# A change to a kernel

A Trainium2 kernel in raw Bass. Each change is traced through the code before it is run; then its result is given, and at the end why.

## The inputs

From the reference program:

~~~python
D_MODEL = 1024
BATCH = 1
SEQ = 256
DEPTH = 1
SSM_EXPAND = 2
SSM_D_INNER = SSM_EXPAND * D_MODEL
SSM_HEAD_DIM = 64
SSM_HEADS = SSM_D_INNER // SSM_HEAD_DIM
SSM_GROUPS = 4
SSM_HPG = SSM_HEADS // SSM_GROUPS
SSM_STATE = 128
SSM_CONV = 4
SSM_CHUNK = 128
SSM_CONV_DIM = SSM_D_INNER + 2 * SSM_GROUPS * SSM_STATE
NSA_HEADS = 16
NSA_HEAD_DIM = 64
NSA_WIDTH = NSA_HEADS * NSA_HEAD_DIM
NSA_KV_GROUPS = 2
NSA_HPG = NSA_HEADS // NSA_KV_GROUPS
NSA_KV_WIDTH = NSA_KV_GROUPS * NSA_HEAD_DIM
CMP_BLOCK = 32
CMP_STRIDE = 16
CMP_HIDDEN = 256
SEL_BLOCK = 64
SEL_TOPK = 4
WINDOW = 512
NSA_QBLOCK = 64
ROPE_THETA = 10000.0
MOE_GROUPS = 4
EXPERTS_PER_GROUP = 8
N_EXPERTS = MOE_GROUPS * EXPERTS_PER_GROUP
EXPERT_TOPK = 2
EXPERT_HIDDEN = 256
NORM_EPS = 1e-6
IN_SIZES = (SSM_D_INNER, SSM_CONV_DIM, SSM_HEADS, NSA_WIDTH, NSA_KV_WIDTH, NSA_KV_WIDTH, NSA_KV_WIDTH, NSA_KV_WIDTH, NSA_KV_WIDTH, NSA_KV_WIDTH, 3 * NSA_HEADS, D_MODEL, D_MODEL)
DEPTH_2 = 2
GRID_W = 64
def setup_inputs(seed=0):
    out = dict(first_inputs(seed))
    for name, value in second_inputs(seed + 1).items():
        if name != "x":
            out[name + "_2"] = value
    return out
def setup_inputs(seed=0):
    import zlib
    import numpy as np
    out = dict(_drawn_inputs(seed))
    spreads = {}
    factors = {'cmp_pe_k': 8.0,
     'cmp_pe_v': 8.0,
     'b_router_group': 5.32,
     'b_router_expert': 4.677,
     'norm1_g_2': 8.0,
     'norm2_g_2': 6.491,
     'ffn_conv_b_2': 7.038,
     'gqa_q_norm_g_2': 8.0,
     'gqa_k_norm_g_2': 8.0,
     'mla_q_norm_g_2': 8.0,
     'mla_kv_norm_g_2': 8.0,
     'final_norm_g_2': 2.785}
    for name, (base, spread) in spreads.items():
        noise = np.random.default_rng([zlib.crc32(name.encode()), seed]).standard_normal(out[name].shape)
        drawn = base * np.exp(spread * noise) if base else spread * noise
        out[name] = jnp.asarray(drawn.astype(out[name].dtype))
    for name, factor in factors.items():
        out[name] = (out[name] * factor).astype(out[name].dtype)
    return out
~~~

## The kernel

This version passes the check below. Parts that the changes do not touch are left out, as marked.

~~~python
import math
from contextlib import ExitStack
import numpy as np
import concourse.bass as bass
from concourse import mybir
F32 = mybir.dt.float32
I32 = mybir.dt.int32
ACT = mybir.ActivationFunctionType
ALU = mybir.AluOpType
AX = mybir.AxisListType
ds = bass.ds
P = 128
D = 1024
KD = D // P
T = 256
# ... lines 16 to 19 left out
GRP, HPG, HD, ST, CONV = 4, 8, 64, 128, 4
HEADS = GRP * HPG
DIN = HEADS * HD
CONV_DIM = DIN + 2 * GRP * ST
NH, NKV, DH = 16, 2, 64
# ... lines 25 to 34 left out
KVG = 4
QL, KVL, RD, ND = 384, 256, 32, 64
QK = ND + RD
FFN = 2816
FB = FFN // P
# ... lines 40 to 42 left out
SLOTW = 4096
NSLOT = 6
# ... lines 45 to 58 left out
VO, _o = {}, 0
for _n, _r in VECS:
    VO[_n] = _o
    _o += _r
# ... lines 63 to 69 stand in the diff
    "mla": (2, 3072), "mlah": (8, 1088), "mlao": (4, 2048),
}
TWO_PI = (6.28125, 0.0019350051879882812,
# ... lines 73 to 79 stand in the diff
        self.branches, self.w, self.gate, self.output = branches, w, gate, output
def pack(w, *cols):
    w = np.concatenate([w[:, a:b] for a, b in cols], axis=1) if cols else w
    k, n = w.shape
    return w.reshape(k // P, P, n).transpose(1, 0, 2).reshape(P, -1)
# ... lines 85 to 122 left out
    gc, gs = axial(64)
# ... lines 124 to 137 left out
def build(nc, dr):
    with ExitStack() as ctx:
        def sb(name, shape, dt=F32):
            return ctx.enter_context(nc.sbuf_tensor(name, shape, dt))
        def sem(name):
            return ctx.enter_context(nc.semaphore(name))
        banks = ctx.enter_context(nc.psum_tensor("bank", [P, 8, 512], F32))
        bank = [banks[:, i, :] for i in range(8)]
        consts = sb("consts", [P, CW])
        cols = sb("cols", [P, VR])
# ... lines 148 to 154 stand in the diff
        ncos = sb("ncos", [P, T])
# ... lines 156 to 163 stand in the diff
            o, w = CO[name]
            return consts[0:rows, o:o + w]
        def col(name, i=0):
            return cols[:, VO[name] + i:VO[name] + i + 1] if isinstance(i, int) else cols[:, ds(i + VO[name], 1)]
        def slot(s, w=SLOTW):
# ... lines 169 to 174 stand in the diff
            def __call__(self, *shape):
# ... lines 176 to 185 left out
        setup_landed = sem("setup_landed")
# ... lines 187 to 199 stand in the diff
            ssm_exp ssm_M ssm_yd ssm_yoff ssm_yo ssm_y ssm_sq ssm_ss ssm_std
# ... lines 201 to 226 left out
        ynorm = pl(DIN // P, T)
# ... lines 228 to 233 stand in the diff
        b_tok, cb = bcb[:, 0:P], bcb[:, P:3 * P].rearrange("p (c t) -> p c t", c=2)
# ... lines 235 to 254 left out
        o_t = pl(KD, T)
# ... lines 256 to 282 left out
        firsts, after, limit, spread = pl(2), pl(1), pl(1), pl(1)
# ... lines 284 to 321 left out
        def since(i, first):
            return not isinstance(i, int) or i >= first
        def upto(i, end):
            return not isinstance(i, int) or i < end
        block = ctx.enter_context(nc.Block())
        @block.sync
        def _(sp):
            used = [0] * NSLOT
            def stream(trips, plan):
                per = {sl: sum(e[1] == sl for e in plan) for _, sl, _ in plan}
                def body(i):
                    for x, (name, sl, chunk) in enumerate(plan):
                        before = sum(e[1] == sl for e in plan[:x])
                        sp.wait_ge(slot_free[sl], i * per[sl] + (used[sl] + before + 1))
                        sp.dma_start(slot(sl, STREAMS[name][1]), dr[name][bass.ts(chunk(i), P), :]) \
                            .then_inc(slot_landed[sl], 16)
                if trips > 1:
                    with sp.Fori(0, trips) as i:
                        body(i)
                else:
                    body(0)
                for _, sl, _ in plan:
                    used[sl] += trips
# ... lines 345 to 349 left out
            sp.dma_start(resid[:, :, 0:T], dr["xt"].rearrange("p (k t) -> p k t", k=KD)).then_inc(setup_landed, 16)
            def c4(q):
                return lambda i: i * 4 + q
            def c2(q):
                return lambda i: i * 2 + q
            def c1(i):
# ... lines 356 to 382 stand in the diff
            def load_down(i, e):
                sp.dma_start(w_down(i % 4), dr["edn"][bass.ts(e, P), :]).then_inc(dn_landed[i % 4], 16)
            sp.wait_ge(slot_free[1], used[1] + 1)
            load_gate_up(1, 1)
            sp.wait_ge(slot_free[2], used[2] + 1)
# ... lines 388 to 397 left out
            for i in range(2, ITEMS):
# ... lines 399 to 404 left out
                if i >= 4:
                    sp.wait_ge(s["moe_y"], i - 3)
                    load_down(i, expert[i])
            sp.wait_ge(over_landed, 32 * ITEMS)
            sp.dma_start(ys, rows_dram[0:NPOS, :].rearrange("(j p) d -> p j d", p=P)).then_inc(s["moe_back"], 16)
            sp.wait_ge(phase, 3 * MOE_PHASE)
# ... lines 411 to 429 stand in the diff
                    stream(4, [("mlah", 2, c2(0)), ("mlah", 3, c2(1))])
# ... lines 431 to 433 left out
            sp.wait_ge(phase, 3 * LAST_PHASE)
            sp.dma_start(dr["out"].rearrange("p (k t) -> p k t", k=KD), resid[:, :, 0:T]).then_inc(s["stored"], 16)
            sp.wait_ge(s["stored"], 16)
        @block.tensor
        def _(pe):
# ... lines 439 to 444 left out
            def end_phase():
                pe.drain().then_inc(phase, 1)
                ended[0] += 1
                pe.wait_ge(phase, 3 * ended[0])
            def landed(sl, i=0):
                pe.wait_ge(slot_landed[sl], (i + used[sl] + 1) * 16)
            def free(*slots):
                for sl in slots:
                    pe.drain().then_inc(slot_free[sl], 1)
            def taken(trips, *slots):
                for sl in slots:
                    used[sl] += trips
            def dot(out, lhs, rhs, k):
# ... lines 458 to 468 stand in the diff
            def ada_cols(out, c, buf, ncol):
                pe.wait_ge(s["ada_rows"], c + 1)
                for x in range(4):
                    last = mm(out[:, 2 * x:2 * x + ncol], row_buf[:, buf, x * P:(x + 1) * P], C("fold")[:, 0:ncol],
                              start=True, stop=True)
                last.then_inc(s["ada_cols"], 1)
# ... lines 475 to 488 left out
            def gemm(trips, slots, per, kb, rhs, w):
                q4 = len(slots) * per
                with pe.Fori(0, trips) as i:
                    for c, sl in enumerate(slots):
# ... lines 493 to 499 left out
                            last.then_inc(s["gemm_mm"], 1)
# ... lines 501 to 507 stand in the diff
                        if gsl != sl:
# ... lines 509 to 529 stand in the diff
                for p in range(N + 3):
                    if p < N:
# ... lines 532 to 534 left out
                        pairs[p].scores(bank[x], bank[x + 1]).then_inc(s["att_S"], 1)
# ... lines 536 to 552 left out
            pe.wait_ge(setup_landed, 16 * SETUP_DMAS)
# ... lines 554 to 556 left out
            last.then_inc(s["vec_turned"], 1)
# ... lines 558 to 564 stand in the diff
            taken(1, 0, 1, 2, 3)
            pe.wait_ge(rest_landed, 16 * REST_DMAS)
# ... lines 567 to 671 left out
            mm(bank[4][:, 2 * HEADS:3 * HEADS], ones, ssm_small[:, 0, :], start=True, stop=True).then_inc(s["dt_pe"], 1)
# ... lines 673 to 676 left out
            group(GRP - 1, True)
# ... lines 678 to 687 stand in the diff
            landed(2)
# ... lines 689 to 717 left out
# ... lines 718 to 723 stand in the diff
                last = dot(bank[4][0:NCMP, 320 + g * DH:320 + (g + 1) * DH],
# ... lines 725 to 736 left out
            def queries(j):
# ... lines 738 to 740 left out
                for u in range(2):
# ... lines 742 to 753 stand in the diff
# ... lines 754 to 758 left out
# ... lines 759 to 765 stand in the diff
                w = P * (qt + 1)
                def scores(*out):
                    for e in range(2):
                        rows = slice(64 * e, 64 * e + 64)
# ... lines 770 to 786 left out
# ... lines 787 to 793 stand in the diff
# ... lines 794 to 873 left out
# ... lines 874 to 897 stand in the diff
                                pe.wait_ge(s["q_std"], c - 1)
                            mm(bank[3][:, :], C("halves"), gq_sq[:, (b - 1) % 3, :], start=True, stop=True).then_inc(s["q_ss"], 1)
                        if since(c, 2):
                            x, xg = (b - 2) % 3, g if b == 2 else g - 1
                            pe.wait_ge(s["q_normed"], c - 1)
# ... lines 903 to 927 stand in the diff
# ... lines 928 to 1016 left out
                with pe.Fori(0, FB // 2) as i:
                    for q in range(2):
                        landed(2 + q, i)
                        pe.wait_ge(s["ffn_ev"], i * 2 + (n["ffn_ev"] + q + 1))
                        for x in range(2):
                            dot(bank[2 * q + x][:, 0:w], lambda k: slot(2 + q)[:, (2 * k + x) * P:(2 * k + x + 1) * P],
# ... lines 1023 to 1028 stand in the diff
                    return act[:, k, 0:w]
# ... lines 1030 to 1034 left out
        def _(act_e):
# ... lines 1036 to 1039 left out
            def end_phase():
                act_e.drain().then_inc(phase, 1)
                ended[0] += 1
                act_e.wait_ge(phase, 3 * ended[0])
# ... lines 1044 to 1065 left out
            def gated_out():
                with act_e.Fori(0, 2) as i:
                    for m in range(4):
                        act_e.wait_ge(s["out_mm"], i * 4 + (n["out_mm"] + m + 1))
                        act_e.wait_ge(s["out_ev"], i * 4 + (n["out_mm"] + m + 1))
                        fn(out_sig[:, m, :], bank[m][:, T:T2], ACT.Sigmoid).then_inc(s["out_sig"], 1)
                n["out_mm"] += 8
            def attention(pairs, done):
                N = len(pairs)
                for p in range(N + 2):
# ... lines 1076 to 1086 left out
                    if p >= 2:
# ... lines 1088 to 1092 left out
                        fn(probs_t[t % 2][:, :, 0:w], banks[:, 4:6, 0:w], ACT.Copy).then_inc(s["att_PT"], 1)
            act_e.wait_ge(s["vec_turned"], 1)
            for v in range(VT):
                r = min(P, VR - v * P)
# ... lines 1097 to 1105 stand in the diff
            fn(nsin[:, :], ang, ACT.Sin)
            fn(ncos[:, :], tmp_rope, ACT.Sin).then_inc(s["rope_sin"], 1)
            act_e.wait_ge(s["ada_ready"], 1)
            shifted(T, 0, 0)
            act_e.wait_ge(s["dt_pe"], 1)
            fn(gates, bank[5][:, 0:160].rearrange("p (c n) -> p c n", c=2)[:, :, HEADS:80], ACT.Sigmoid).then_inc(s["gates_ready"], 1)
# ... lines 1112 to 1130 left out
            def group(g, last_group):
# ... lines 1132 to 1164 left out
                for b in range(2):
                    act_e.wait_ge(s["ssm_z"], g * 2 + (b + 1))
                    last = fn(zs[:, 2 * b:2 * b + 2, :], bank[7 - b][:, :], ACT.Silu)
# ... lines 1168 to 1173 stand in the diff
            group(GRP - 1, True)
            act_e.wait_ge(s["ssm_y"], GRP)
# ... lines 1176 to 1256 left out
            for l in range(2):
                norm(T2, 0, 1 + l, updated=l == 1)
                if l == 0:
# ... lines 1260 to 1263 left out
                    def block_step(b, g):
                        c = g * 3 + b
                        if upto(g, KVG):
                            act_e.wait_ge(s["q_mm"], c + 5)
                            fn(gq_sq[:, b, :], bank[b][:, :], ACT.Square).then_inc(s["q_sq"], 1)
                        if since(c, 1):
                            x = (b - 1) % 3
                            act_e.wait_ge(s["q_ss"], c)
                            if x < 2:
                                last = fn(gq_std[:, x, :], bank[3][:, :], ACT.Sqrt, bias=C("eps64"))
                            else:
                                last = fn(gq_std[:, x, :], bank[3][:, :], ACT.Sqrt, scale=1.0 / DH, bias=C("eps"))
# ... lines 1276 to 1282 stand in the diff
                    end_phase()
# ... lines 1284 to 1317 left out
                with act_e.Fori(0, FB // 2) as i:
                    for q in range(2):
# ... lines 1320 to 1328 left out
                        fn(g, g, ACT.Silu).then_inc(s["ffn_silu"], 1)
                n["ffn_ev"] += FB
            norm(T)
# ... lines 1332 to 1338 stand in the diff
            nc.gpsimd.memset(xs[:, :, NPOS:NPOS + CAP], 0.0).then_inc(s["moe_zeroed"], 1)
# ... lines 1340 to 1358 left out
        def _(ve):
# ... lines 1360 to 1366 left out
            def end_phase():
                ve.drain().then_inc(phase, 1)
                ended[0] += 1
                ve.wait_ge(phase, 3 * ended[0])
            def ada_copy(b, c, buf):
                ve.wait_ge(s["ada_mm"], c + 1)
                V.tensor_copy(row_buf[:, buf, :], bank[b][:, :]).then_inc(s["ada_rows"], 1)
            def ada_bias(layer, src, chunks, first, ncol, bias):
                src = src.rearrange("p (n c) -> p n c", c=2)[:, :, 0:ncol]
# ... lines 1376 to 1381 stand in the diff
                                           cols[:, gain:gain + KD], ALU.add, ALU.mult)
                ve.drain()
            def norm(w, gain, out, shifted):
# ... lines 1385 to 1387 left out
                for k in range(KD):
                    for part in range(w // T):
                        a, b = part * T, (part + 1) * T
                        last = V.scalar_tensor_tensor(out[:, k, a:b], resid[:, k, a:b], gain(part)[:, k:k + 1],
# ... lines 1392 to 1401 stand in the diff
                            V.tensor_tensor(dst, bank[m][:, 0:T], out_sig[:, m, :], ALU.mult).then_inc(s["out_ev"], 1)
                        else:
# ... lines 1404 to 1411 stand in the diff
                    for m in range(per_trip):
# ... lines 1413 to 1543 left out
            def group(g, last_group):
# ... lines 1545 to 1561 left out
                def decayed(u):
                    ve.wait_ge(s["ssm_exp"], g * 4 + (u + 1))
                    m = mexp[:, u % 2, :].rearrange("p (h t) -> p h t", h=4)
                    V.tensor_tensor(m, m, cb[:, u // 2, :].unsqueeze(1).to_broadcast([P, 4, P]), ALU.mult) \
# ... lines 1566 to 1571 stand in the diff
                decayed(3)
# ... lines 1573 to 1582 left out
# ... lines 1583 to 1588 stand in the diff
# ... lines 1589 to 1593 left out
# ... lines 1594 to 1601 stand in the diff
# ... lines 1602 to 1610 left out
            for x, name in enumerate(("cmp_pe_k", "cmp_pe_v")):
                pe_cols = cols[:, VO[name]:VO[name] + 16]
                for g in range(NKV):
                    src = bank[5 + x][:, g * T:(g + 1) * T].rearrange("p (c j) -> p j c", j=STRIDE)
                    for h in range(2):
                        rows = slice(64 * h, 64 * h + 64)
                        for late in range(2):
                            V.tensor_tensor(blk[x][rows, 8 * late:8 * late + 8, g * NCMP:(g + 1) * NCMP],
# ... lines 1619 to 1624 stand in the diff
# ... lines 1625 to 1627 left out
            for j in range(4):
                for b in range(3):
                    for u in range(2):
                        V.tensor_copy(gsel[:, j, 8 * b + 4 * u:8 * b + 4 * u + 4].rearrange("p (h q) -> p h q", h=2),
# ... lines 1632 to 1646 stand in the diff
                if since(j, 1):
# ... lines 1648 to 1675 left out
# ... lines 1676 to 1682 stand in the diff
# ... lines 1683 to 1831 left out
# ... lines 1832 to 1837 stand in the diff
                if l == 0:
                    def block_step(b, g):
                        c = g * 3 + b
                        if since(c, 1) and upto(c - 1, 3 * KVG):
                            x, xg = (b - 1) % 3, g if b >= 1 else g - 1
                            ve.wait_ge(s["q_std"], c)
                            V.reciprocal(gq_std[:, x, :], gq_std[:, x, :])
                            ve.drain()
                            gain = VO["gqa_q_norm_g_2"] if x < 2 else VO["gqa_k_norm_g_2"]
                            V.scalar_tensor_tensor(gqa_block(x, xg), bank[x][:, :], cols[:, gain:gain + 1], gq_std[:, x, :],
                                                   ALU.mult, ALU.mult)
                            ve.drain().then_inc(s["q_normed"], 1)
                        if since(c, 2):
                            x, xg = (b - 2) % 3, g if b == 2 else g - 1
                            block = gqa_block(x, xg)[:, 0:T]
                            V.tensor_tensor(gq_cos, block, C("gcos"), ALU.mult)
                            ve.wait_ge(s["q_rot"], c + (4 - 1))
                            V.tensor_tensor(gq_sin, bank[4][:, 0:T], C("gsin"), ALU.mult)
# ... lines 1856 to 1869 stand in the diff
                        block_step(b, KVG)
# ... lines 1871 to 1921 left out
                with ve.Fori(0, FB // 2) as i:
                    for q in range(2):
# ... lines 1924 to 1933 left out
                            ve.drain() if tap == 0 else ve.drain().then_inc(s["ffn_taps"], 1)
# ... lines 1935 to 1941 stand in the diff
def kernel(**inputs):
# ... lines 1943 to 1945 left out
    def rows(a):
        return np.broadcast_to(a, (P,) + a.shape)
    w_in, up, down, ada2 = x["w_in"][0], x["ffn_w_up_2"], x["ffn_w_down_2"], x["ada_w_2"]
    vec = dict(x)
    vec["d_skip"] = np.repeat(x["d_skip"], HD)
    for name in ("gqa_q_norm_g_2", "gqa_k_norm_g_2"):
# ... lines 1952 to 1957 stand in the diff
    o_b, o_c = O_XBC + DIN, O_XBC + DIN + GRP * ST
# ... lines 1959 to 1965 stand in the diff
        "wso": [pack(x["w_ssm_out"][0], c) for c in n256],
# ... lines 1967 to 1970 left out
        "nga": [np.concatenate([pack(x["w_nsa_out"][0], c), pack(w_in, span(O_GA, i, 256))], axis=1)
                for i, c in enumerate(n256)],
# ... lines 1973 to 1979 stand in the diff
        "up": [pack(up[i // FB], span(0, i % FB, P), span(FFN, i % FB, P)) for i in range(2 * FB)],
# ... lines 1981 to 1985 left out
    arrays = {name: np.concatenate(c, axis=0) for name, c in chunks.items()}
# ... lines 1987 to 1992 left out
    arrays["ctxt"] = pack(x["ctx_2"][0].T)
# ... lines 1994 to 1999 stand in the diff
    nc = bacc.Bacc("TRN2", target_bir_lowering=False, num_devices=1)
    sent, dr = {}, {}
    for name, a in arrays.items():
        sent[f"in_{name}"] = np.ascontiguousarray(a)
        dr[name] = nc.dram_tensor(f"in_{name}", a.shape, mybir.dt.from_np(a.dtype), kind="ExternalInput").ap()
# ... lines 2005 to 2008 left out
~~~

## The check

Each version is built for the chip and then run in the instruction-level simulator with its race detector on. The run must end, and the outputs must be finite and agree with the reference within bounds. A version can fail by a data race, a semaphore race, a deadlock, NaN or inf, wrong values, a read of memory that it has not written, or a refusal by the build. The simulator fills memory that was never written with NaN and refuses most reads of bytes that still belong to an earlier tile. The race detector takes semaphore waits and drains, with what follows from them, as order. Queue order serves between TensorE's matmuls and transposes, except in the row-tile case below; on another engine it does not order a compute instruction's write after an earlier compute instruction's read, whatever the distance. It also counts as data races, when nothing orders them, two engines on one PSUM bank and 32-partition quadrant, reads included; two matmuls from different row tiles of one tiling mode into one bank and quadrant; and two Pool instructions in which different Q7 cores both read or both write the same 16 partitions, the cores being counted from each operand's start partition. A wait on an engine's compute instruction covers its earlier compute instructions. Most reads of SBUF or PSUM bytes last written under another tensor's name are refused, padding included.

## Change 1, to the kernel above

~~~diff
--- before.py
+++ after.py
@@ -63,7 +63,7 @@
 VR = _o
 VT = -(-VR // P)
 STREAMS = {
-    "ada": (12, 4096), "z": (4, 4096), "x": (4, 4096), "bc": (4, 2048), "wso": (4, 4096), "gs": (4, 2048),
+    "ada": (4, 4096), "adat": (8, 4096), "z": (4, 4096), "x": (4, 4096), "bc": (4, 2048), "wso": (4, 4096), "gs": (4, 2048),
     "kv": (2, 3072), "cw1": (2, 4096), "q": (4, 2048), "nga": (4, 4096), "wo": (4, 2048),
     "egu": (NE, 4096), "edn": (NE, 2048),
     "ada2": (24, 4096), "gqav": (1, 2048), "gqa": (4, 3072), "gqao": (4, 2048), "up": (2 * FB, 2048), "down": (16, FB * P),
@@ -73,7 +73,7 @@
           2 * math.pi - 6.28125 - 0.0019350051879882812)
 PI_BELOW = 3.1415925
 NSA_QUERIES, MOE_PHASE, GQA_QUERIES, MLA_LOW_RANK, MLA_QUERIES, LAST_PHASE = 4, 8, 11, 13, 14, 16
-SETUP_DMAS, REST_DMAS = 1 + VT + 2, 6
+SETUP_DMAS, REST_DMAS = 1 + VT + 2, 8
 class Pair:
     def __init__(self, scores=None, values=None, tiles=(), branches=1, w=0, gate=None, output=None):
         self.scores, self.values, self.tiles = scores, values, tiles
@@ -148,7 +148,6 @@
         resid = sb("resid", [P, KD, T2])
         hn = sb("hn", [P, KD, T2])
         ring = sb("ring", [P, NSLOT * SLOTW])
-        w_small = sb("w_small", [P, KD, HEADS + 3 * NH])
         w_route = sb("w_route", [P, KD, NG + NE])
         w_cmp2 = sb("w_cmp2", [P, 2, 192])
         rows32 = sb("rows32", [P, 3 * HEADS + NG + NE])
@@ -156,8 +155,10 @@
         nsin = sb("nsin", [P, T])
         ada = [sb(f"ada{i}", [P, 48, 2]) for i in range(3)]
         mod = [sb(f"mod{i}", [P, 2, 2, KD]) for i in range(3)]
-        csil = sb("csil", [P, 2, KD, 32])
-        ckv_rstd = sb("ckv_rstd", [P, 512])
+        csil = sb("csil", [P, KD, 32])
+        c_rows = sb("c_rows", [P, 2, D])
+        ckv_rstd = c_rows[:, 0, 0:512]
+        ada_sum = sb("ada_sum", [P, 17])
         rstd = sb("rstd", [P, 512])
         arena = sb("arena", [P, 12288])
         def C(name, rows=P):
@@ -169,6 +170,8 @@
             return ring[:, s * SLOTW:s * SLOTW + w]
         def w_down(q):
             return ring[:, 2 * SLOTW + q * SLOTW // 2:2 * SLOTW + (q + 1) * SLOTW // 2]
+        def w_gqa(g):
+            return ring[:, SLOTW + g * 3072:SLOTW + (g + 1) * 3072]
         class Place:
             def __init__(self, buf, at=0):
                 self.buf, self.at = buf, at
@@ -187,13 +190,14 @@
         rest_landed = sem("rest_landed")
         slot_landed = [sem(f"slot{i}_landed") for i in range(NSLOT)]
         slot_free = [sem(f"slot{i}_free") for i in range(NSLOT)]
+        gqa_landed = [sem(f"gqa{i}_landed") for i in range(KVG)]
         gu_landed = [sem(f"gate_up{i}_landed") for i in range(2)]
         dn_landed = [sem(f"down{i}_landed") for i in range(4)]
         over_landed = sem("rows_of_experts_landed")
         phase = sem("phase_ended")
         rows_dram = nc.dram_tensor("expert_rows", (NPOS + CAP, D), F32, kind="Internal").ap()
         names = """
-            vec_turned vec_ready csil_zeroed csil_ready ada_mm ada_rows ada_cols ada_ready
+            vec_turned vec_ready csil_zeroed csil_ready rows_ready ada_mm ada_rows ada_cols ada_ready
             sq_ready ss_ready std_ready hn_scaled hn_ready rope_reduced rope_sin
             dt_pe dt_dve dt_act group_done gsm_ready
             ssm_z ssm_zs ssm_x ssm_acc ssm_taps ssm_conv ssm_tok ssm_bcb ssm_xw ssm_E ssm_Ex ssm_state ssm_stT ssm_seg
@@ -228,6 +232,8 @@
         zs = pl(4, T)
         conv = pl(6, T)
         xdt = pl(2, 512)
+        w_small = xdt.rearrange("p a b -> p (a b)")[:, 0:KD * (HEADS + 3 * NH)].rearrange("p (k n) -> p k n", k=KD)
+        c_row = ynorm[:, 12:16, :].rearrange("p a t -> p (a t)")
         yssm = pl(4, T)
         pl = Place(spare)
         xw, bcb, state_t, e_bc, yoff = pl(512), pl(3 * P), pl(512), pl(512), pl(4, P)
@@ -356,27 +362,26 @@
                 return i
             def at(n):
                 return lambda i: n + i
-            def ada2(first):
-                return [("ada2", 1 + q, (lambda q: lambda i: i * 3 + (first + q))(q)) for q in range(3)]
             stream(1, [("ada", q, at(q)) for q in range(4)])
             sp.dma_start(rows32[:, 0:2 * HEADS], dr["ssm_rows"]).then_inc(rest_landed, 16)
             sp.dma_start(rows32[:, 3 * HEADS:], dr["route_rows"]).then_inc(rest_landed, 16)
-            sp.dma_start(w_small[:, :, :], dr["w_small"].rearrange("p (k n) -> p k n", k=KD)).then_inc(rest_landed, 16)
+            sp.dma_start(w_small, dr["w_small"].rearrange("p (k n) -> p k n", k=KD)).then_inc(rest_landed, 16)
+            sp.dma_start(c_row, dr["c_rows"][:, 0:D]).then_inc(rest_landed, 16)
+            sp.dma_start(c_rows[:, :, :], dr["c_rows"][:, D:3 * D].rearrange("p (v d) -> p v d", v=2)).then_inc(rest_landed, 16)
             sp.dma_start(w_route[:, :, :], dr["w_route"].rearrange("p (k n) -> p k n", k=KD)).then_inc(rest_landed, 16)
             sp.dma_start(w_cmp2[:, :, :], dr["w_cmp2"].rearrange("p (k n) -> p k n", k=2)).then_inc(rest_landed, 16)
             sp.dma_start(resid[:, :, T:T2], dr["ctxt"].rearrange("p (k t) -> p k t", k=KD)).then_inc(rest_landed, 16)
             stream(1, [("x", 1, at(0)), ("bc", 2, at(0))])
-            stream(GRP - 1, [("x", 1, at(1)), ("bc", 2, at(1)), ("z", 0, c1)])
-            stream(1, [("z", 0, at(GRP - 1))])
-            stream(1, [("ada", 1, at(4)), ("wso", 2, at(0)), ("gs", 3, at(0)), ("wso", 0, at(1)), ("ada", 4, at(5)),
-                       ("gs", 5, at(1)), ("ada", 1, at(6)), ("ada", 4, at(7)), ("wso", 2, at(2)), ("gs", 3, at(2)),
-                       ("ada", 1, at(8)), ("ada", 4, at(9)), ("wso", 0, at(3)), ("gs", 5, at(3)), ("ada", 1, at(10)),
-                       ("ada", 4, at(11))])
-            stream(1, [("kv", 2, at(0)), ("kv", 3, at(1)), ("cw1", 1, at(0)), ("cw1", 0, at(1))])
-            stream(4, [("q", 2, c1), ("ada2", 3, c1)])
-            stream(1, [("nga", 1, at(0)), ("nga", 2, at(1)), ("ada2", 0, at(4)), ("ada2", 3, at(5)), ("ada2", 0, at(6)),
-                       ("ada2", 3, at(7)), ("nga", 1, at(2)), ("ada2", 0, at(8)), ("ada2", 3, at(9)), ("nga", 2, at(3)),
-                       ("ada2", 0, at(10)), ("ada2", 3, at(11))])
+            stream(GRP - 1, [("x", 1, at(1)), ("adat", 3, c2(0)), ("bc", 2, at(1)), ("z", 0, c1), ("adat", 3, c2(1))])
+            stream(1, [("adat", 3, at(6)), ("z", 0, at(GRP - 1)), ("adat", 3, at(7))])
+            stream(1, [("wso", 2, at(0)), ("gs", 3, at(0)), ("wso", 0, at(1)), ("gs", 5, at(1)), ("ada2", 1, at(0)),
+                       ("ada2", 4, at(1)), ("wso", 2, at(2)), ("gs", 3, at(2)), ("ada2", 1, at(2)), ("wso", 0, at(3)),
+                       ("gs", 5, at(3)), ("ada2", 4, at(3))])
+            stream(1, [("cw1", 1, at(0)), ("kv", 2, at(0)), ("kv", 3, at(1)), ("ada2", 4, at(4)), ("ada2", 5, at(5)),
+                       ("cw1", 0, at(1)), ("ada2", 4, at(6)), ("ada2", 5, at(7))])
+            stream(4, [("q", 2, c1)])
+            stream(1, [("nga", 1, at(0)), ("ada2", 0, at(8)), ("ada2", 3, at(9)), ("nga", 2, at(1)), ("nga", 1, at(2)),
+                       ("ada2", 0, at(10)), ("nga", 2, at(3)), ("ada2", 3, at(11))])
             stream(2, [("wo", 3, c2(0)), ("wo", 0, c2(1))])
             def load_gate_up(i, e):
                 sp.dma_start(slot(i % 2), dr["egu"][bass.ts(e, P), :]).then_inc(gu_landed[i % 2], 16)
@@ -411,19 +416,35 @@
             def up_stream(l):
                 def load(j, q):
                     sp.dma_start(slot(2 + q, STREAMS["up"][1]), dr["up"][bass.ts(j, P), :]).then_inc(slot_landed[2 + q], 16)
+                def load_ada(i, sl):
+                    sp.dma_start(slot(sl), dr["ada2"][bass.ts(i, P), :]).then_inc(slot_landed[sl], 16)
                 for q in range(2):
                     sp.wait_ge(slot_free[2 + q], used[2 + q] + 1)
                     load(FB * l + q, q)
+                if l == 0:
+                    for sl in range(2):
+                        sp.wait_ge(slot_free[sl], used[sl] + 1)
+                        load_ada(12 if sl == 0 else 23, sl)
                 with sp.Fori(1, FB // 2) as i:
                     for q in range(2):
                         sp.wait_ge(s["ffn_mm"], i * 4 + (2 * FB * l + 2 * q - 2))
                         load(i * 2 + (FB * l + q), q)
+                    if l == 0:
+                        sp.wait_ge(slot_free[0], i + (used[0] + 1))
+                        load_ada(i + 12, 0)
                 for q in range(2):
                     used[2 + q] += 1
+                if l == 0:
+                    used[0] += FB // 2
+                    used[1] += 1
             for l in range(2):
                 if l == 0:
-                    stream(1, [("gqav", 1, c1)])
-                    stream(4, [("gqa", 0, c1)] + ada2(12))
+                    stream(1, [("gqav", 0, c1)])
+                    for sl in (1, 2, 3):
+                        sp.wait_ge(slot_free[sl], used[sl] + 1)
+                    for g in range(KVG):
+                        sp.dma_start(w_gqa(g), dr["gqa"][bass.ts(g, P), :]).then_inc(gqa_landed[g], 16)
+                    sp.wait_ge(s["q_mm"], 4 + 3 * KVG)
                     stream(2, [("gqao", 1, c2(0)), ("gqao", 2, c2(1))])
                 else:
                     stream(1, [("mla", 0, at(0)), ("mla", 1, at(1))])
@@ -458,11 +479,11 @@
                 for i in range(k):
                     last = mm(out, lhs(i), rhs(i), start=i == 0, stop=i == k - 1)
                 return last
-            def ada_rows(b, sl, count, which):
+            def ada_rows(b, sl, count):
                 pe.wait_ge(slot_landed[sl], count * 16)
                 for k in range(KD):
                     o = 32 * (k % 4)
-                    last = mm(bank[b][o:o + 32, :], csil[:, which, k, :], slot(sl)[:, k * 512:(k + 1) * 512],
+                    last = mm(bank[b][o:o + 32, :], csil[:, k, :], slot(sl)[:, k * 512:(k + 1) * 512],
                               start=k < 4, stop=k >= 4)
                 last.then_inc(s["ada_mm"], 1)
                 free(sl)
@@ -501,7 +522,7 @@
                         free(sl)
                 taken(trips, *slots)
                 n["gemm_mm"] += trips * q4
-            def gated_out(pairs, kb, rhs, gate_at, ada_slots, which, chunk, ready):
+            def gated_out(pairs, kb, rhs, gate_at):
                 with pe.Fori(0, 2) as i:
                     for c, (sl, gsl) in enumerate(pairs):
                         landed(sl, i)
@@ -509,21 +530,15 @@
                             landed(gsl, i)
                         for b in range(2):
                             m = c * 2 + b
-                            x = ada_slots[m]
-                            ada_rows(4 + m % 2, x, i * ada_slots.count(x) + (used[x] + ada_slots[:m].count(x) + 1), which)
                             pe.wait_ge(s["out_ev"], i * 4 + (n["out_mm"] + m + 1))
                             dot(bank[m][:, 0:T], lambda k: slot(sl)[:, (k * 2 + b) * P:(k * 2 + b + 1) * P], rhs, kb)
                             last = dot(bank[m][:, T:T2],
                                        lambda k: slot(gsl)[:, gate_at + (k * 2 + b) * P:gate_at + (k * 2 + b + 1) * P],
                                        lambda k: hn[:, k, 0:T], KD)
                             last.then_inc(s["out_mm"], 1)
-                            if m == 0:
-                                pe.wait_ge(s["ada_ready"], i + ready)
-                            ada_cols(bank[6][:, 8 * m:8 * m + 8], i * 4 + (chunk + m), m % 3, 1 + which)
                         free(*sorted({sl, gsl}))
                 for sl, gsl in pairs:
                     taken(2, *{sl, gsl})
-                taken(2, *ada_slots)
                 n["out_mm"] += 8
             def attention(pairs, per, done, outs):
                 N = len(pairs)
@@ -558,7 +573,7 @@
             pe.wait_ge(s["csil_ready"], 1)
             norm(T)
             for q in range(4):
-                ada_rows(q, q, 1, 0)
+                ada_rows(q, q, 1)
                 if q >= 1:
                     ada_cols(bank[4][:, (q - 1) * 8:q * 8], q - 1, (q - 1) % 3, 1)
             ada_cols(bank[4][:, 24:32], 3, 0, 1)
@@ -678,10 +693,12 @@
             taken(GRP, 0, 1, 2)
             pe.wait_ge(s["ssm_sq"], GRP)
             squares()
+            taken(2 * GRP, 3)
             end_phase()
             for sl in (4, 5):
                 pe.sem_inc(slot_free[sl], 1)
-            gated_out([(2, 3), (0, 5)], DIN // P, lambda k: ynorm[:, k, :], 0, (1, 4, 1, 4), 0, 4, 1)
+            gated_out([(2, 3), (0, 5)], DIN // P, lambda k: ynorm[:, k, :], 0)
+            taken(2, 1, 4)
             end_phase()
             def kvw(sl, x):
                 return lambda k: slot(sl)[:, k * 384 + x * P:k * 384 + (x + 1) * P]
@@ -718,6 +735,7 @@
             last.then_inc(s["hid_mm"], 1)
             free(1, 0)
             taken(1, 0, 1, 2, 3)
+            taken(2, 4, 5)
             pe.wait_ge(s["hid_silu"], 1)
             dot(bank[4][:, 256:256 + 2 * NCMP], lambda k: w_cmp2[:, k, 0:P], lambda k: hid[:, k, :], 2)
             for g in range(NKV):
@@ -742,12 +760,10 @@
                     last = dot(bank[0][:, u * T:(u + 1) * T], lambda k: slot(2)[:, (2 * k + u) * P:(2 * k + u + 1) * P], hx, KD)
                 last.then_inc(s["q_mm"], 1)
                 free(2)
-                ada_rows(6, 3, j + (used[3] + 1), 1)
                 if since(j, 1):
                     turn_cmp(j - 1)
                 pe.wait_ge(s["q_raw"], j + 1)
                 mm(bank[1][:, :], C("pnsa"), q_raw, start=True, stop=True).then_inc(s["q_rot"], 1)
-                ada_cols(bank[3][:, 256:264], j + 12, 0, 2)
                 pe.wait_ge(s["q_roped"], j + 1)
                 for t, (u, half, qt) in enumerate(order):
                     last = mm(bank[2 + half][:, (2 * u + qt) * NCMP:(2 * u + qt + 1) * NCMP],
@@ -759,7 +775,7 @@
             with pe.Fori(1, 4) as j:
                 queries(j)
             turn_cmp(3)
-            taken(4, 2, 3)
+            taken(4, 2)
             n["q_mm"] += 4
             end_phase()
             def nsa_pair(j, u, qt):
@@ -787,7 +803,8 @@
                 return Pair(scores, values, tiles=[x * P for x in range(2 * (qt + 1))])
             attention([nsa_pair(j, u, qt) for j in range(4) for u in range(2) for qt in range(2)], 2, 0, 0)
             end_phase()
-            gated_out([(1, 1), (2, 2)], KD, lambda k: o_t[:, k, :], 2048, (0, 3, 0, 3), 1, 16, 7)
+            gated_out([(1, 1), (2, 2)], KD, lambda k: o_t[:, k, :], 2048)
+            taken(2, 0, 3)
             end_phase()
             gemm(2, (3, 0), 2, KD, lambda k: merged[:, k, :], T)
             norm(T)
@@ -874,24 +891,22 @@
             for l in range(2):
                 norm(T2)
                 if l == 0:
-                    landed(1)
+                    landed(0)
                     for t in range(4):
                         last = dot(bank[6 + t // 2][:, (t % 2) * T:(t % 2 + 1) * T], lambda k: hn_block(k)[:, t * P:(t + 1) * P],
-                                   lambda k: slot(1)[:, k * T:(k + 1) * T], KD)
+                                   lambda k: slot(0)[:, k * T:(k + 1) * T], KD)
                     last.then_inc(s["v_mm"], 1)
-                    free(1)
-                    taken(1, 1)
+                    free(0)
+                    taken(1, 0)
                     def block_step(b, g):
                         c = g * 3 + b
                         if upto(g, KVG):
                             if b == 0:
-                                landed(0, g)
+                                pe.wait_ge(gqa_landed[g], 16)
                             if since(c, 3):
                                 pe.wait_ge(s["q_normed"], c - 2)
-                            dot(bank[b][:, :], lambda k: slot(0)[:, k * 384 + b * P:k * 384 + (b + 1) * P],
+                            dot(bank[b][:, :], lambda k: w_gqa(g)[:, k * 384 + b * P:k * 384 + (b + 1) * P],
                                 lambda k: hn[:, k, :], KD).then_inc(s["q_mm"], 1)
-                            if b == 2:
-                                free(0)
                         if since(c, 1) and upto(c - 1, 3 * KVG):
                             pe.wait_ge(s["q_sq"], c)
                             if since(c, 2):
@@ -903,25 +918,11 @@
                             if since(c, 3):
                                 pe.wait_ge(s["q_roped"], c + (4 - 2))
                             mm(bank[4][:, 0:T], C("pgqa"), gqa_block(x, xg)[:, 0:T], start=True, stop=True).then_inc(s["q_rot"], 1)
-                        if b == 0 and since(g, 1):
-                            if since(g, 2):
-                                pe.wait_ge(s["ada_ready"], g + 8)
-                            for x in range(3):
-                                ada_cols(bank[5][:, 8 * x:8 * x + 8], g * 3 + (21 + x), x, 2)
-                        if upto(g, KVG):
-                            if b == 0 and not since(g, 1):
-                                pe.wait_ge(s["v_ready"], 1)
-                            if b == 2:
-                                pe.wait_ge(s["ada_rows"], g * 3 + 25)
-                            ada_rows(6 + b % 2, 1 + b, g + (used[1 + b] + 1), 1)
-                    for b in range(3):
-                        block_step(b, 0)
-                    with pe.Fori(1, KVG) as g:
+                    for g in range(KVG):
                         for b in range(3):
                             block_step(b, g)
                     for b in range(2):
                         block_step(b, KVG)
-                    taken(4, 0, 1, 2, 3)
                     end_phase()
                     def gqa_pair(g, b, qt):
                         nk = 4 if qt < 2 else 2
@@ -1023,6 +1024,9 @@
                                 lambda k: hn_block(k)[:, 0:w], KD).then_inc(s["ffn_mm"], 1)
                 free(2, 3)
                 taken(FB // 2, 2, 3)
+                if l == 0:
+                    taken(FB // 2, 0)
+                    taken(1, 1)
                 n["ffn_ev"] += FB
                 def act_block(k):
                     pe.wait_ge(s["ffn_ev"], n["ffn_ev"] + 2 - FB + max(k + 1, FB - 1))
@@ -1097,9 +1101,7 @@
                 fn(cols[:, v * P:v * P + r], bank[v][:, 0:r], ACT.Copy)
             act_e.drain()
             act_e.wait_ge(s["csil_zeroed"], 1)
-            for x, name in enumerate(("c", "c_2", "c_ctx_2")):
-                last = fn(csil[:, (x + 1) // 2, :, max(x - 1, 0)], cols[:, VO[name]:VO[name] + KD], ACT.Silu)
-            last.then_inc(s["csil_ready"], 1)
+            fn(csil[:, :, 0], cols[:, VO["c"]:VO["c"] + KD], ACT.Silu).then_inc(s["csil_ready"], 1)
             act_e.wait_ge(setup_landed, 16 * SETUP_DMAS)
             sums(T, False)
             act_e.wait_ge(s["rope_reduced"], 1)
@@ -1168,6 +1170,9 @@
                 last.then_inc(s["ssm_zs"], 1)
             for x in range(3):
                 newest(0, x)
+            act_e.wait_ge(rest_landed, 16 * REST_DMAS)
+            fn(c_row, c_row, ACT.Silu)
+            fn(c_rows[:, :, :], c_rows[:, :, :], ACT.Silu).then_inc(s["rows_ready"], 1)
             group(0, False)
             with act_e.Fori(1, GRP - 1) as g:
                 group(g, False)
@@ -1276,7 +1281,7 @@
                             last.then_inc(s["q_std"], 1)
                     for b in range(3):
                         block_step(b, 0)
-                    with act_e.Fori(1, KVG) as g:
+                    for g in range(1, KVG):
                         for b in range(3):
                             block_step(b, g)
                     block_step(0, KVG)
@@ -1332,7 +1337,7 @@
             end_phase()
         @block.gpsimd
         def _(pool):
-            nc.gpsimd.memset(csil[:, :, :, :], 0.0).then_inc(s["csil_zeroed"], 1)
+            nc.gpsimd.memset(csil[:, :, :], 0.0).then_inc(s["csil_zeroed"], 1)
             def copy(out, src):
                 return nc.gpsimd.tensor_copy(out, src)
             pool.wait_ge(phase, 3 * (MOE_PHASE - 1))
@@ -1376,6 +1381,22 @@
                 V.tensor_tensor(ada[layer][:, ds(first * 4, chunks * 4), 0:ncol], src,
                                 cols[:, ds(first * 4 + bias, chunks * 4)].unsqueeze(2).to_broadcast([P, chunks * 4, ncol]),
                                 ALU.add).then_inc(s["ada_ready"], 1)
+            sums = [ada_sum[:, 8 * x:8 * x + 8].rearrange("p (n c) -> p n c", c=2) for x in range(2)]
+            dropped = ada_sum[:, 16:17].to_broadcast([P, D])
+            def ada_turned(sl, landings, layer, first, x, blocks, frees):
+                if landings is not None:
+                    ve.wait_ge(slot_landed[sl], landings)
+                ncol = 1 if layer == 0 else 2
+                for b in blocks:
+                    for v in range(ncol):
+                        V.scalar_tensor_tensor(dropped, slot(sl)[:, b * D:(b + 1) * D], 1.0,
+                                               c_row if layer == 0 else c_rows[:, v, :], ALU.mult, ALU.mult,
+                                               accum_out=sums[x][:, b, v:v + 1])
+                ve.drain().then_inc(slot_free[sl], 1) if frees else ve.drain()
+                m, lo = len(blocks), blocks[0]
+                bias = VO["b_ada"] if layer == 0 else VO["ada_b_2"] + 48 * (layer - 1)
+                V.tensor_tensor(ada[layer][:, ds(first + lo, m), 0:ncol], sums[x][:, lo:lo + m, 0:ncol],
+                                cols[:, ds(first + (lo + bias), m)].unsqueeze(2).to_broadcast([P, m, ncol]), ALU.add)
             def modulate(layer, which, ncol, gain):
                 for part in range(ncol):
                     V.scalar_tensor_tensor(mod[layer][:, which, part, :], ada[layer][:, 8 + 24 * which:16 + 24 * which, part], 1.0,
@@ -1392,10 +1413,12 @@
                                                       rstd[:, a:b], ALU.mult, ALU.mult)
                     last.then_inc(s["hn_scaled"] if shifted else s["hn_ready"], 1)
                 norms[0] += 1
-            def gated_out(first, layer, bias, chunk, before):
+            def gated_out(first, ada_slots, taken, chunk):
                 with ve.Fori(0, 2) as i:
                     for m in range(4):
-                        ada_copy(4 + m % 2, i * 4 + (chunk + m), m % 3)
+                        sl = ada_slots[m // 2]
+                        ada_turned(sl, i * 16 + 16 * (taken[m // 2] + 1) if m % 2 == 0 else None, 1, i * 8 + (chunk + m // 2) * 4,
+                                   m // 2, range(2) if m % 2 == 0 else range(2, 4), m % 2 == 1)
                         ve.wait_ge(s["out_sig"], i * 4 + (n["out_mm"] + m + 1))
                         dst = merged[:, ds(i * 4 + m, 1), :].rearrange("p a t -> p (a t)")
                         if first:
@@ -1404,8 +1427,6 @@
                             V.tensor_tensor(out_tmp[:, m % 2, :], bank[m][:, 0:T], out_sig[:, m, :], ALU.mult)
                             ve.drain()
                             V.tensor_tensor(dst, dst, out_tmp[:, m % 2, :], ALU.add).then_inc(s["out_ev"], 1)
-                    ve.wait_ge(s["ada_cols"], i * 4 + (chunk + 4))
-                    ada_bias(layer, bank[6][:, 0:32], 4, i * 4 + before, 1 if first else 2, bias)
                 n["out_mm"] += 8
             def gemm(trips, per_trip, w, gate, layer=0):
                 with ve.Fori(0, trips) as i:
@@ -1566,6 +1587,9 @@
                         .then_inc(s["ssm_M"], 1)
                 decayed(0)
                 decayed(1)
+                if not since(g, 1):
+                    ve.wait_ge(s["rows_ready"], 1)
+                ada_turned(3, g * 32 + 32, 0, g * 8 + 16, 0, range(4), True)
                 if not last_group:
                     taps(g + 1, 1)
                 decayed(2)
@@ -1583,6 +1607,7 @@
                 ve.drain()
                 V.tensor_tensor(yssm[:, :, P:T], yssm[:, :, P:T], yoff, ALU.add)
                 ve.drain()
+                ada_turned(3, g * 32 + 48, 0, g * 8 + 20, 1, range(4), True)
                 ve.wait_ge(s["ssm_zs"], g + 1)
                 V.tensor_tensor(yssm, yssm, zs, ALU.mult)
                 ve.drain().then_inc(s["ssm_y"], 1)
@@ -1594,8 +1619,10 @@
             group(GRP - 1, True)
             normed(GRP - 1)
             end_phase()
-            gated_out(True, 0, VO["b_ada"], 4, 4)
-            end_phase()
+            gated_out(True, (1, 4), (1 + GRP, 0), 0)
+            end_phase()
+            for x in range(2):
+                ada_turned(4 + x, 16 * 3, 1, 16 + 4 * x, x, range(4), True)
             ve.wait_ge(s["kv_mm"], 1)
             V.tensor_copy(v_tok.rearrange("p b t d -> p (b t d)"), bank[2][:, :])
             ve.wait_ge(s["kv_raw"], 1)
@@ -1619,6 +1646,8 @@
                                             src[rows, h:STRIDE:2, late:late + NCMP],
                                             pe_cols[rows, 8 * late:8 * late + 8].unsqueeze(2).to_broadcast([64, 8, NCMP]), ALU.add)
             ve.drain().then_inc(s["kv_ready"], 1)
+            for x in range(2):
+                ada_turned(4 + x, 16 * 4, 1, 24 + 4 * x, x, range(4), True)
             ve.wait_ge(s["cmp_mm"], 1)
             V.tensor_copy(k_cmp, bank[4][:, 256:256 + 2 * NCMP])
             V.tensor_copy(v_cmp[0:NCMP].rearrange("p g d -> p (g d)"), bank[4][0:NCMP, 320:320 + 2 * DH])
@@ -1632,15 +1661,12 @@
                                       gv_[:, u, j, :, :, b])
             ve.drain()
             def queries(j):
-                ada_copy(6, j + 12, 0)
                 ve.wait_ge(s["q_raw"], j + 1)
                 V.tensor_tensor(q_t, q_raw, over(ncos8, 2), ALU.mult)
                 ve.wait_ge(s["q_rot"], j + 1)
                 V.tensor_tensor(q_tmp, bank[1][:, :].rearrange("p (a t) -> p a t", a=2), over(nsin8, 2), ALU.mult)
                 ve.drain()
                 V.tensor_tensor(q_t, q_t, q_tmp, ALU.add)
-                ve.wait_ge(s["ada_cols"], j + 13)
-                ada_bias(1, bank[3][:, 256:264], 1, j, 2, VO["ada_b_2"])
                 ve.drain().then_inc(s["q_roped"], 1)
                 V.tensor_copy(q_all[:, ds(j * 2, 2), :], q_t)
                 ve.wait_ge(s["cs_mm"], j + 1)
@@ -1676,7 +1702,7 @@
             attention([nsa_pair(j, u, qt) for j in range(4) for u in range(2) for qt in range(2)], 2, 0,
                       lambda g, b: V.tensor_copy(o_t[:, g // 2 + 4 * (g % 2), :], b[:, 0:T]))
             end_phase()
-            gated_out(False, 1, VO["ada_b_2"], 16, 4)
+            gated_out(False, (0, 3), (8, 12), 8)
             end_phase()
             gemm(2, 4, T, 16)
             modulate(0, 1, 1, VO["norm2_g"])
@@ -1832,6 +1858,7 @@
             norm(T, lambda part: cols[:, VO["final_g"]:VO["final_g"] + KD], resid, False)
             end_phase()
             for l in range(2):
+                ve.drain()
                 for which, name in enumerate(("norm1_g_2", "norm2_g_2")):
                     modulate(1 + l, which, 2, VO[name] + KD * l)
                 norm(T2, lambda part: mod[1 + l][:, 0, part, :], hn, True)
@@ -1856,14 +1883,7 @@
                             ve.drain()
                             V.tensor_tensor(block, gq_cos, gq_sin, ALU.add)
                             ve.drain().then_inc(s["q_roped"], 1)
-                        if b == 0 and since(g, 1):
-                            ve.wait_ge(s["ada_cols"], g * 3 + 24)
-                            ada_bias(2, bank[5][:, 0:24], 3, g * 3 - 3, 2, VO["ada_b_2"] + 48)
-                        if upto(g, KVG):
-                            ada_copy(6 + b % 2, g * 3 + (24 + b), b)
-                    for b in range(3):
-                        block_step(b, 0)
-                    with ve.Fori(1, KVG) as g:
+                    for g in range(KVG):
                         for b in range(3):
                             block_step(b, g)
                     for b in range(2):
@@ -1935,7 +1955,11 @@
                         ve.wait_ge(s["ffn_silu"], j + (n["ffn_ev"] + 1))
                         V.tensor_tensor(act[:, ds(j, 1), 0:w].rearrange("p a t -> p (a t)"), ffn_acc[:, 2 * q, 0:w],
                                         ffn_acc[:, 2 * q + 1, 0:w], ALU.mult).then_inc(s["ffn_ev"], 1)
+                        if l == 0:
+                            ada_turned(0, i * 16 + 16 * 14 if q == 0 else None, 2, i * 4, q, range(2 * q, 2 * q + 2), q == 1)
                 n["ffn_ev"] += FB
+                if l == 0:
+                    ada_turned(1, 16 * 13, 2, 44, 0, range(4), True)
                 gemm(2, 4, w, 40, 1 + l)
             norm(T, lambda part: cols[:, VO["final_norm_g_2"]:VO["final_norm_g_2"] + KD], resid, False)
             end_phase()
@@ -1952,6 +1976,8 @@
         vec[name] = np.tile(x[name], 2)
     def span(o, i, w):
         return o + i * w, o + (i + 1) * w
+    def turned(w, i):
+        return w[:, i * 512:(i + 1) * 512].T.reshape(4, P, D).transpose(1, 0, 2).reshape(P, 4 * D)
     n256 = [span(0, i, 256) for i in range(4)]
     g_in, u_q, u_kv = x["gqa_w_in_2"][0], x["mla_w_uq_2"][0], x["mla_w_ukv_2"][0]
     wg, wu, wd = x["w_exp_gate"][0], x["w_exp_up"][0], x["w_exp_down"][0]
@@ -1959,7 +1985,8 @@
     mla_in = x["mla_w_in_2"][0]
     wide = np.zeros((P, 3072 - 2304), np.float32)
     chunks = {
-        "ada": [pack(x["w_ada"][0], span(0, i, 512)) for i in range(12)],
+        "ada": [pack(x["w_ada"][0], span(0, i, 512)) for i in range(4)],
+        "adat": [turned(x["w_ada"][0], i) for i in range(4, 12)],
         "z": [pack(w_in, span(O_Z, g, 512)) for g in range(4)],
         "x": [pack(w_in, span(O_XBC, g, 512)) for g in range(4)],
         "bc": [pack(w_in, span(o_b, g, P), span(o_c, g, P)) for g in range(4)],
@@ -1973,7 +2000,7 @@
         "wo": [pack(x["w_o"][0], c) for c in n256],
         "egu": [pack(np.concatenate([wg[e][:, 0:P], wu[e][:, 0:P], wg[e][:, P:FH], wu[e][:, P:FH]], axis=1)) for e in range(NE)],
         "edn": [pack(wd[e]) for e in range(NE)],
-        "ada2": [pack(ada2[i // 12], span(0, i % 12, 512)) for i in range(24)],
+        "ada2": [turned(ada2[i // 12], i % 12) for i in range(24)],
         "gqav": [pack(g_in, (1280, 1536))],
         "gqa": [pack(g_in, span(0, g, 256), span(1024, g, 64), span(1024, g, 64)) for g in range(4)],
         "gqao": [pack(x["gqa_w_out_2"][0], c) for c in n256],
@@ -1994,6 +2021,7 @@
     arrays["positions"] = rows(x["positions"][0])
     arrays["ssm_rows"] = rows(np.concatenate([x["dt_bias"][0], x["a_log"][0]]))
     arrays["route_rows"] = rows(np.concatenate([x["b_router_group"][0], x["b_router_expert"][0]]))
+    arrays["c_rows"] = rows(np.concatenate([x["c"].reshape(-1), x["c_2"].reshape(-1), x["c_ctx_2"].reshape(-1)]))
     arrays["w_small"] = pack(w_in, (O_DT, O_DT + HEADS), (O_GN, O_GN + 3 * NH))
     arrays["w_route"] = pack(np.concatenate([x["w_router_group"][0], x["w_router_expert"][0]], axis=1))
     arrays["w_cmp2"] = pack(np.concatenate([x["cmp_w2_k"][0], x["cmp_w2_k"][0], x["cmp_w2_v"][0]], axis=1))
~~~

### Trace

**Step 1. Inventory.**
- STREAMS: `ada` shrinks to 4 chunks and `adat` (8 chunks) is new. REST_DMAS goes from 6 to 8.
- Buffers: `w_small` moves into `xdt`, `c_row` into `ynorm[:, 12:16]`, and `ckv_rstd` into `c_rows`. `csil` halves and `ada_sum` [P,17] is new. `w_gqa(g)` covers ring slots 1 to 3.
- Semaphores: `gqa_landed[4]` and `rows_ready` are new.
- SP: new stream orders, up-front gqa loads, and ada chunks 12..23 loaded in the FFN of l=0.
- PE: ada matmuls after the first four go, and the `taken` counts change. The gqa loop is unrolled.
- ACT: one `csil` column is written, and silu of the `c` rows is new. The gqa loop is unrolled.
- Pool: the memset shape changes.
- Vector: `ada_turned` comes into groups, both `gated_out`, the kv phase and FFN, and `ada_copy`/`ada_bias` go from both `gated_out`, queries and gqa. A drain precedes `modulate`.
- Host: `turned` packing and `c_rows`.

**Step 2. Layout and arithmetic.** `turned` gives `[P, 4*D]`, where block b, partition p holds column 512i+128b+p along D. The product with `c_row` summed over D is that ada column, in the place `ada[.., first+b]`. `c_rows` holds c_2 then c_ctx_2, matching the old `csil` columns 0 and 1. The sum rests on `accum_out` adding. The Trainium skill (its VectorE scalar-operand and accumulator page) describes accumulators but not this operation's fold, so some doubt stays. `dropped` is a step-0 output that is never read, and its element count equals the input's, 1024.

**Step 3. Rest DMAs.** Two rows32, `w_small`, `c_row`, `c_rows`, `w_route`, `w_cmp2` and ctxt make 8, which matches. `w_small` needs 8*80=640 of `xdt`'s 1024 words. Its matmul feeds dt, and `xdt` is a product of dt, so later writes follow `dt_pe`. Does either early DMA hit setup temporaries in the arena? Those placements are in left-out lines.

**Step 4. c_row lifetime.** ACT waits `rest_landed` 128, then does the two silus. The second carries `rows_ready`, which covers the first. Vector waits for it in group 0. The last read is in group 3's second `ada_turned`, and `normed(3)` comes after its `ve.drain()`. The ynorm blocks of groups 0 to 2 are other bytes.

**Step 5. Slot 3 in SSM.** After the first ada, `slot_free[3]` is seed 1 + PE 1 = 2. SP waits i*2+2 and i*2+3.
- Trip 0: 2 is met at once; 3 comes from Vector's first turn.
- Trip 2: 6, 7.
- The tail: 8, 9.

Vector waits landings g*32+32 and g*32+48: 32/48 for g=0, 64/80 for g=1, 128/144 for g=3. Nine loads give 144. PE has 1+`taken(2*GRP,3)`=9, so gs waits 160. Columns g*8+16 and g*8+20 run 16..44, which are chunks 4..11.

Can SP block? `adat(2g+1)` waits only for Vector's first turn of g. That needs `adat(2g)`, x(g+1) and possibly bc(g+1) and z(g), all issued earlier. No cycle appears.

**Step 6. First gated_out.** Slot 1 has 1+4=5 landings, and Vector waits i*16+96. Slot 4 waits 16, 32. First = 0, 4, 8, 12 agree with ada2 0..3 in slots 1, 4, 1, 4. SP's `("ada2", 1, at(2))` needs Vector's m=1 free of trip 0, which depends only on resident data. PE now runs without Vector's ada traffic. Its bank[m] is guarded by `out_ev`, which follows `out_sig`, so ACT's read of the upper half is covered. `out_tmp[:, m % 2]`, used only in the second `gated_out`, is rewritten two m later, with the drain of the m between them in the way.

**Step 7. kv phase.** Slot 4 had 2 loads and slot 5 had 2 gs, so the waits 16*3 and 16*4 match. Columns 16, 20, 24, 28 match ada2 4..7. `slot_free[5]` is 1+2=3, met by PE frees. `cw1` chunk 1 is issued before the loads that need Vector's frees of this phase, so PE is not starved. Could NSA buffers lie over ring slots 4 and 5? `Place(spare)` lines for this phase are left out, and the printed lines show no conflict.

**Step 8. ada_sum reuse.** `ada_turned` ends in a read of `sums[x]` with no drain. Groups and kv alternate x=0,1, and each call drains before its own add, so the next use of the same x has a drain between. Within `gated_out`, m=0 and m=1 share x=0 but use blocks 0..1 and 2..3. FFN q=0/1 use different x. The final slot 1 call with x=0 comes after q=1's drain. Each accumulator read comes after `ve.drain()`.

**Step 9. Queries.** Removed waits: `ada_mm`, `ada_rows`, `ada_cols` and PE's on `slot_landed[3]`. PE's bank 1 rewrite still follows `q_roped` of j-1, given after Vector's read of bank 1. Banks 2/3 are rewritten after `q_roped` j+1, behind Vector's earlier read. `q_t` plus `q_tmp` keeps drains before and after.

**Step 10. Second gated_out.** Slot 0: 1+4+2+1=8. Slot 3: 1+8+2+1=12. Both match `(8, 12)`. Columns 32..44 match ada2 8..11. Then wo in slot 3 waits 15: 1+1+8+2+1+2=15.

**Step 11. GQA.** `w_gqa(3)` ends at 4096+12288=16384, the end of slot 3, and gqav sits in slot 0. PE waits `gqa_landed[g]`≥16 and keeps `q_normed` for banks. `v_ready` went together with the bank 6/7 ada rows it guarded. SP waits q_mm 4+12=16 before gqao overwrites slots 1 and 2, and those increments sit on the dots' last matmuls. Python g satisfies `since`/`upto` for c=0, 6, 11 and for the tail g=4.

**Step 12. FFN.** Slot 0 landings: 8+2+2(wo)+1(gqav)=13, then 16*14 at i=0 and 16*24 at i=10. Slot 1: 1+4+2+1+2+2=12, then 16*13. SP waits i+14: 15 at i=1, which is seed 1 + 13 frees + Vector's first. Chunks 12..22 give columns 0..40 and 23 gives 44. PE's `taken` equals SP's 11 and 1. SP's wait at trip i needs Vector's trip i-1, whose up weights are already loaded.

**Step 13. ada readers.** Layer 0's gate follows `end_phase` drains, layer 1's `modulate` follows phases, and layer 2's follows the added `ve.drain()`. `ckv_rstd` is written in l=1, after the last `c_rows` read.

**Step 14. Space.** Growth is 6144+68-1024-2560=2628 bytes, unpadded. CW and VR are hidden, so no total can be formed.

**Step 15. Weighing.** The counts and orders traced above agree. Remaining risk lies in hidden placements: `c_row` and `w_small` against setup temporaries, slots 4/5 in kv, and space. The riskiest printed access is Vector's read of slot 3 against SP's reload, closed by `ve.drain().then_inc(slot_free[sl], 1)`. The forecast is a pass.

Verdict before the run: it passes the check (chance of passing: 75 in 100).

### Result

The version was refused by the build.

~~~text
AssertionError: TensorScalarPtr output 0 (ada_sum): the access pattern [[17, 128], [0, 1024]] ([step, count] pairs, steps in elements) names some elements more than once. No semaphore wait can go between two writes of one instruction, and bass does not define which of them stays (an accumulating DMA loses additions). Name each element once, or split the instruction into several, each waiting for the one before to complete.
  line 1363, in build: @block.vector
  line 1616, in _: group(0, False)
  line 1592, in group: ada_turned(3, g * 32 + 32, 0, g * 8 + 16, 0, range(4), True)
  line 1392, in ada_turned: V.scalar_tensor_tensor(dropped, slot(sl)[:, b * D:(b + 1) * D], 1.0,
~~~

## Trying a fix

The build refuses `TensorScalarPtr output 0 (ada_sum)` with pattern `[[17, 128], [0, 1024]]`: 128 partitions at a row step of 17, then 1024 elements at step 0. That is `dropped = ada_sum[:, 16:17].to_broadcast([P, D])`, added by the change, so one instruction writes one word 1024 times in each partition. Group 0 is merely the first call; all calls share this line. A repair must give each product its own element. Writing over the landed block needs no space, and the slot is freed only after a drain. Layers 1 and 2 read each block twice, however, so the first product must still serve the second column. Storing the second `c_rows` row as a quotient by the first makes that second in-place product equal weight times second row.

~~~diff
--- before.py
+++ after.py
@@ -159,5 +159,5 @@
         c_rows = sb("c_rows", [P, 2, D])
         ckv_rstd = c_rows[:, 0, 0:512]
-        ada_sum = sb("ada_sum", [P, 17])
+        ada_sum = sb("ada_sum", [P, 16])
         rstd = sb("rstd", [P, 512])
         arena = sb("arena", [P, 12288])
@@ -1383,12 +1383,13 @@
                                 ALU.add).then_inc(s["ada_ready"], 1)
             sums = [ada_sum[:, 8 * x:8 * x + 8].rearrange("p (n c) -> p n c", c=2) for x in range(2)]
-            dropped = ada_sum[:, 16:17].to_broadcast([P, D])
             def ada_turned(sl, landings, layer, first, x, blocks, frees):
                 if landings is not None:
                     ve.wait_ge(slot_landed[sl], landings)
                 ncol = 1 if layer == 0 else 2
-                for b in blocks:
-                    for v in range(ncol):
-                        V.scalar_tensor_tensor(dropped, slot(sl)[:, b * D:(b + 1) * D], 1.0,
+                for v in range(ncol):
+                    if v:
+                        ve.drain()
+                    for b in blocks:
+                        V.scalar_tensor_tensor(slot(sl)[:, b * D:(b + 1) * D], slot(sl)[:, b * D:(b + 1) * D], 1.0,
                                                c_row if layer == 0 else c_rows[:, v, :], ALU.mult, ALU.mult,
                                                accum_out=sums[x][:, b, v:v + 1])
@@ -1590,4 +1591,10 @@
                 if not since(g, 1):
                     ve.wait_ge(s["rows_ready"], 1)
+                    V.reciprocal(c_rows[:, 0, :], c_rows[:, 0, :])
+                    ve.drain()
+                    V.tensor_tensor(c_rows[:, 1, :], c_rows[:, 1, :], c_rows[:, 0, :], ALU.mult)
+                    ve.drain()
+                    V.reciprocal(c_rows[:, 0, :], c_rows[:, 0, :])
+                    ve.drain()
                 ada_turned(3, g * 32 + 32, 0, g * 8 + 16, 0, range(4), True)
                 if not last_group:
~~~

Every output now names 1024 distinct elements. A drain separates the two columns, and the existing drain before `slot_free` orders the new slot writes before a reload. No semaphore count changes and `ada_sum` shrinks by one word. The quotient adds a few fp32 roundings and needs the first silu row to hold no exact zero, which drawn inputs make unlikely. Hidden placements, the space total and the accumulator's fold remain the larger doubts. Chance of passing: 66 in 100.

The patched version passed the check.

The run confirms that the build accepts the in-place products and that values stay within bounds; the patched version was not run on a chip. The patch cures the fault for the check: each product has its own element. It gives up intact weights in the slots, adds drains, and needs a first `c_rows` row without an exact zero, for which no guard exists. The three added drains around the reciprocals were not tested singly. No other place needs mending.

## Why change 1 failed

The rule comes from the build's message: an instruction's output must name each element once, even when nobody reads it. The `accum_out` sum is not what was refused. Before the change no such output existed: the matrix products were summed by TensorE in PSUM, and `ada_copy` and `ada_bias` wrote each element of `row_buf` and `ada` once per instruction.

On a chip. The build refuses this version, so no program exists and nothing reaches a chip.

The trace in hindsight. Step 2 went wrong. It looked straight at the operand and closed it: "`dropped` is a step-0 output that is never read, and its element count equals the input's, 1024." Two things were assumed: that an unread output may overlap itself, and that a matching count makes it legal. The Trainium skill's DMA page warns against a destination of "a step of 0 with a count above 1" for one DMA, which should have prompted the same question here. Its Vector operand page says that writes are counted exactly, which the count satisfied.

Step 15's forecast of a pass is false too. It names slot 3's reload as the riskiest printed access and leaves the one unusual operand out of the ranking. Step 14's growth of 2628 bytes recounts correctly: 6144 + 68 - 1024 - 2560. The slot and landing counts of steps 5 to 12 were not run in the failing version. The patched version keeps them unchanged and passes, and its correct values also settle step 2's doubt whether `accum_out` adds.

To carry over. Write out the [step, count] pairs of every output that a change adds, the ordinary output of an instruction wanted only for its `accum_out` included: a `to_broadcast` view used as an output names one element many times, and the build refuses it even if nothing reads it.
